# A change to a kernel

A Trainium2 kernel in raw Bass. Each change is traced through the code before it is run; then its result is given, and at the end why.

## The inputs

From the reference program:

~~~python
D_MODEL = 1024
BATCH = 1
SEQ = 512
DEPTH = 2
DEC_BATCH = 1
DEC_SEQ = 64
PAST_LEN = 1024
CHUNK = 64
MIX = D_MODEL
A_HEADS = 8
A_KV_HEADS = 2
A_HEAD_DIM = (MIX // 2) // A_HEADS
WINDOW = 128
WINDOW_CHUNKS = WINDOW // CHUNK
ROPE_THETA = 500000.0
ROPE_DIM = A_HEAD_DIM // 4
M_HEADS = 4
M_HEAD_DIM = (MIX // 2) // M_HEADS
D_FF = 4 * D_MODEL
NORM_EPS = 1e-6
NEG = -1e30
A_Q = A_HEADS * A_HEAD_DIM
A_KV = A_KV_HEADS * A_HEAD_DIM
M_W = M_HEADS * M_HEAD_DIM
IN_COLS = A_Q + 2 * A_KV + 4 * M_W + 2 * M_HEADS
kernel_name = 'hymba_mlstm_swa_sink_streaming_step'
_drawn_inputs = setup_inputs
def setup_inputs(seed: int = 0) -> dict:
    key = jax.random.key(seed)
    ks = jax.random.split(key, 20)
    f32 = jnp.float32
    nrm = lambda k, s: jax.random.normal(k, s, dtype=f32)
    gate_b = jnp.concatenate([
        0.1 * nrm(ks[9], (DEPTH, M_HEADS)),
        jnp.linspace(3.0, 6.0, M_HEADS, dtype=f32)[None, :] + 0.1 * nrm(ks[10], (DEPTH, M_HEADS))], axis=-1)
    return {
        'x_prompt': nrm(ks[0], (BATCH, SEQ, D_MODEL)),
        'x_sample': nrm(ks[1], (DEC_BATCH, DEC_SEQ, D_MODEL)),
        'cache_k': nrm(ks[2], (DEPTH, DEC_BATCH, WINDOW, A_KV_HEADS, A_HEAD_DIM)),
        'cache_v': nrm(ks[3], (DEPTH, DEC_BATCH, WINDOW, A_KV_HEADS, A_HEAD_DIM)),
        'state_C': 0.1 * nrm(ks[4], (DEPTH, DEC_BATCH, M_HEADS, M_HEAD_DIM, M_HEAD_DIM)),
        'state_n': 0.1 * nrm(ks[5], (DEPTH, DEC_BATCH, M_HEADS, M_HEAD_DIM)),
        'state_m': 0.5 * nrm(ks[6], (DEPTH, DEC_BATCH, M_HEADS)),
        'norm1_g': 1.0 + 0.02 * nrm(ks[7], (DEPTH, D_MODEL)),
        'w_in': nrm(ks[8], (DEPTH, D_MODEL, IN_COLS)) * D_MODEL ** -0.5,
        'gate_b': gate_b,
        'attn_sink': 0.5 * nrm(ks[11], (DEPTH, A_HEADS)),
        'mnorm_g': 1.0 + 0.02 * nrm(ks[12], (DEPTH, M_W)),
        'w_out': nrm(ks[13], (DEPTH, MIX, D_MODEL)) * MIX ** -0.5,
        'norm2_g': 1.0 + 0.02 * nrm(ks[14], (DEPTH, D_MODEL)),
        'w_up': nrm(ks[15], (DEPTH, D_MODEL, D_FF)) * D_MODEL ** -0.5,
        'w_down': nrm(ks[16], (DEPTH, D_FF, D_MODEL)) * D_FF ** -0.5,
        'final_g': 1.0 + 0.02 * nrm(ks[17], (D_MODEL,)),
    }
def setup_inputs(seed=0):
    import zlib
    import numpy as np
    out = dict(_drawn_inputs(seed))
    spreads = {}
    factors = {'attn_sink': 8.0, 'mnorm_g': 5.29, 'final_g': 8.245, 'norm2_g': 2.972}
    for name, (base, spread) in spreads.items():
        noise = np.random.default_rng([zlib.crc32(name.encode()), seed]).standard_normal(out[name].shape)
        drawn = base * np.exp(spread * noise) if base else spread * noise
        out[name] = __import__('jax').numpy.asarray(drawn.astype(out[name].dtype))
    for name, factor in factors.items():
        out[name] = (out[name] * factor).astype(out[name].dtype)
    return out
~~~

## The kernel

This version passes the check below. Parts that the changes do not touch are left out, as marked.

~~~python
from contextlib import ExitStack
import concourse.bass as bass
from concourse import mybir
F32 = mybir.dt.float32
F32R = mybir.dt.float32r
ALU = mybir.AluOpType
ACT = mybir.ActivationFunctionType
AX = mybir.AxisListType
P = 128
DM = 1024
KT = DM // P
SEQ, DEC = 512, 64
T = SEQ + DEC
HALF = T // 2
DEPTH = 2
L = 64
NC = T // L
SAMPLE = NC - 1
NP = (NC + 1) // 2
WIN = 128
AH, AG, AD = 8, 2, 64
AJ = AH // AG
MH, MD = 4, 128
AQ, AKV, MW = AH * AD, AG * AD, MH * MD
COL_K, COL_V = AQ, AQ + AKV
COL_MQ = AQ + 2 * AKV
COL_MK, COL_MV, COL_MO = COL_MQ + MW, COL_MQ + 2 * MW, COL_MQ + 3 * MW
COL_GATE = COL_MQ + 4 * MW
FF = 4 * DM
GROUPS = FF // DM
EPS = 1e-6
A_SCALE = float(AD) ** -0.5
K_SCALE = float(MD) ** -0.5
ROPE_DIM = AD // 4
E_TOP, E_LOW = 1e30, 1e-36
PAST = 1024
S_GATE = 0
S_AK, S_AV = 1, 2
S_AQ = 3
S_MK, S_MQ, S_MO, S_MV = 7, 11, 15, 19
S_WOA, S_WOM = 23, 27
S_MLP = 31
SLOTS = S_MLP + GROUPS * 2 * KT
TILES = SLOTS + 8
PAIRS = 1 + (SLOTS - 1) // 2
C_ID, C_ONE, C_COS, C_SIN = 0, 128, 256, 832
C_R = 1408
R_SEL, R_ROW, R_NEG, R_ID = 0, 1024, 1280, 1536
R_COLS = 1664
# ... lines 50 to 67 left out
        for which, base in ((h, 0), (MH + h, 64)):
# ... lines 69 to 76 left out
S_FILL = 6
A_FILL = (9, 3, 1)
P_FILL = (2, 2)
M_FILL = (1, 2)
M_LAST = (1, 0)
def hymba_step(nc, inputs, outs):
# ... lines 83 to 85 left out
    with ExitStack() as ctx:
        def sem(name):
            return ctx.enter_context(nc.semaphore(name))
        base = (nc.sbuf_base + 63) // 64 * 64
        top = [base]
        def place(name, shape, dt=F32, where=None):
            size = 4
            for n in shape[1:]:
                size *= n
            off = top[0] if where is None else where
            if where is None:
                top[0] += (size + 31) // 32 * 32
                assert top[0] <= nc.sbuf_usable_end, (name, top[0] - nc.sbuf_usable_end)
            return nc.alloc_sbuf_tensor_at(name, shape, dt, offset=off)
        x = place("x", [P, KT, T])
        xg = place("xg", [P, KT, T], where=top[0])
        xh = place("xh", [P, KT, T], F32R)
        xl = place("xl", [P, KT, T], F32R)
        hh_off = top[0]
        hid_h = place("hid_h", [P, KT, T], F32R)
        hl_off = top[0]
        hid_l = place("hid_l", [P, KT, T], F32R)
        rstage = place("rstage", [P, R_COLS], where=hl_off)
        upper = 4 * T * 4
        qbd = [place("qbd_a", [P, 2, NC, AG, L], where=hh_off + upper),
               place("qbd_b", [P, 2, NC, AG, L], where=hl_off + upper)]
        z = place("z", [P, 4 * MH, T])
        kT = place("kT", [P, T])
        vT = place("vT", [P, T])
        rms = place("rms", [P, T])
        ssum = place("ssum", [P, T])
        tmp = [place(f"tmp{i}", [P, T]) for i in range(3)]
        sqr = tmp[2]
        stage = place("stage", [P, 2, KT * 2 * P])
        w_hi = place("w_hi", [P, 2, KT * P], F32R)
        w_lo = place("w_lo", [P, 2, KT * P], F32R)
        io = place("io", [P, 2 * P])
        ident, ones = io[:, 0:P], io[:, P:2 * P]
        rconst = place("rconst", [P, R_COLS], F32R)
        bcr = place("bcr", [P, T], F32R)
        ncr = place("ncr", [P, T], F32R)
        acl = place("acl", [P, T + L], F32R)
        gains = place("gains", [P, 56])
        cst = place("cst", [P, 2, MH, MD + 1])
        g9 = place("g9", [P, 6 * 16])
        gT = place("gT", [P, 2, NP * MH])
        small = place("small", [P, 64])
        kout = place("kout", [P, 2, P])
        arena = top[0]
        vwin = place("vwin", [P, NC, P])
        kcT = place("kcT", [P, WIN])
        kraw = place("kraw", [P, WIN])
        vcache = place("vcache", [P, WIN])
        prob = place("prob", [P, AJ, WIN + L])
        pT1 = place("pT1", [P, AJ * P])
        pT2 = place("pT2", [L, AJ * P])
        end = top[0]
        top[0] = arena
        ktok = place("ktok", [P, MH, MD])
        vtok = place("vtok", [P, MH, MD])
        wsv = place("wsv", [P, MH, MD + 1])
        eexp = place("eexp", [P, MH, L])
        sw = place("sw", [P, MH, L])
        qw = place("qw", [P, MH, L])
        nq = place("nq", [P, MH, L])
        dsq = place("dsq", [P, MH, L])
        hsq = place("hsq", [P, MH, L])
        rstd = place("rstd", [P, MH, L])
        top[0] = max(top[0], end)
        cout = place("cout", [P, 2, MH * MD], where=arena)
        def row(i, q=0):
            return z[32 * q:32 * q + MH, 8 + i, :]
        eps_col = small[:, 0:1]
        sink_c = [small[:, 8 + AJ * l:8 + AJ * (l + 1)] for l in range(DEPTH)]
        nsink_c = [small[:, 16 + AJ * l:16 + AJ * (l + 1)] for l in range(DEPTH)]
        bi_c = [small[0:MH, 24 + l:25 + l] for l in range(DEPTH)]
        ms_c = [small[0:MH, 26 + l:27 + l] for l in range(DEPTH)]
        bf_c = [small[32:32 + MH, 24 + l:25 + l] for l in range(DEPTH)]
        att_s = small[:, 32:64]
        def gain(n, k):
            r = 2 * DEPTH if n == 2 * DEPTH else n // 2 + (DEPTH if n % 2 else 0)
            return gains[:, r * KT + k:r * KT + k + 1]
        psum = ctx.enter_context(nc.psum_tensor("psum", [P, 8, 512], F32))
        acc = [psum[:, 2 * i:2 * i + 2, 0:HALF] for i in range(2)]
        two = lambda ap: ap.rearrange("p (a t) -> p a t", a=2)
        s_const = sem("s_const")
        s_xin = [sem(f"s_xin{t}") for t in range(5)]
# ... lines 173 to 177 left out
        s_evac = sem("s_evac")
# ... lines 179 to 187 left out
        s_dve, s_act, s_pool = sem("s_dve"), sem("s_act"), sem("s_pool")
        s_rot = sem("s_rot")
        s_tab = sem("s_tab")
        s_gf, s_g1, s_g2, s_g3, s_g4 = sem("s_gf"), sem("s_g1"), sem("s_g2"), sem("s_g3"), sem("s_g4")
# ... lines 192 to 196 left out
        s_T, s_pt1, s_pt2, s_pv = sem("s_T"), sem("s_pt1"), sem("s_pt2"), sem("s_pv")
        s_aoh, s_ao = sem("s_aoh"), sem("s_ao")
# ... lines 199 to 208 left out
        def tile_of(s):
            return s if s < S_WOA else (S_WOA + 2 * (s - S_WOA) if s < S_MLP else s + 8)
        def end_tile(g):
            return TILES * (g // SLOTS) + tile_of(g % SLOTS + 1)
# ... lines 213 to 217 left out
        def plan_fills(kind, first, end, counts, at_last):
            u = first
            for c in range(NC):
                for i, n in enumerate(at_last if c == SAMPLE else counts):
                    fills[kind, c, i] = (u, min(u + n, end))
                    u = min(u + n, end)
            fills[kind, NC, 0] = (u, end)
# ... lines 225 to 229 left out
        def slots_done(kind, c, i):
            a, b = fills[kind, c, i]
            return range(-(-(a + 1) // 8) - 1, b // 8) if b > a else range(0)
        def tiles_done(kind, c, i):
            return [(u // 8, u % 8 // 4, u % 8 == 7) for u in range(*fills[kind, c, i])
                    if u % 8 == 7 or (u >= 8 * S_WOA and u % 8 == 3)]
        def gate_pieces(c, i):
            done = []
            for cc in range(NC):
                for ii in range(3):
                    ready = 4 * (min(max(fills["a", cc, ii][1] // 8, S_MO), S_MV) - S_MO)
                    now = range(len(done), min(ready, len(done) + 1))
                    done += now
                    if (cc, ii) == (c, i):
                        return [(n // 4, n % 4) for n in now]
            rest = range(len(done), 4 * MH)
            return [(n // 4, n % 4) for n in (rest[2:] if i else rest[:2])]
        def x_ready(n, k):
            if n == 0:
                return (s_x0a if k % 2 else s_x0), k // 2 + 1
            l, second = (n - 1) // 2, n % 2
            return s_evac, TILES * l + (S_WOA + 8 if second else TILES - 8) + k + 1
        def keys(c):
            return WIN + L if c >= 2 else (c + 1) * L
        def n_pt1(l, c):
            return (NC - 1) * l + max(c - 1, 0)
        def n_pt2(l, c):
            return (NC - 1) * l + (c if c < 2 else c - 1)
        def seen(c):
            return slice(0, (c % 2 + 1) * L)
        def ends_pair(c):
            return c % 2 == 1 or c == SAMPLE
        block = ctx.enter_context(nc.Block())
        @block.sync
        def _(sp):
# ... lines 265 to 269 left out
            for l in range(DEPTH):
                for p in range(S_MLP // 2 + 1):
# ... lines 272 to 291 left out
                    else:
                        cols = slice((p % 2) * 4 * P, (p % 2 + 1) * 4 * P)
                        d3 = dst.rearrange("p (k c) -> p k c", k=AJ)
                        if p < 14:
                            for g in range(AG):
                                sp.dma_start(d3[g * AD:(g + 1) * AD], w_out[l, g * AJ * AD:(g + 1) * AJ * AD, cols].rearrange(
                                    "(j p) c -> p j c", p=AD)).then_inc(s_ld[n % 2], 16)
                        else:
                            sp.dma_start(d3, w_out[l, AQ:, cols].rearrange("(k p) c -> p k c", p=P)).then_inc(s_ld[n % 2], 16)
# ... lines 301 to 324 left out
            def link(ins):
                chain[0] += 1
                ins.then_inc(s_pool, 1)
                pool.wait_ge(s_pool, chain[0])
# ... lines 329 to 359 left out
        def _(act):
            chain = [0]
            def link(ins):
                chain[0] += 1
                ins.then_inc(s_act, 1)
                act.wait_ge(s_act, chain[0])
            A = nc.scalar.activation
            zf = z[:, :, :].rearrange("p a t -> p (a t)")
            def split(g):
# ... lines 369 to 375 left out
                if s == 0:
                    act.wait_ge(s_gz, 2)
                    A(w_hi[:, g % 2, :].rearrange("p (k a b) -> p k a b", k=KT, b=32)[:, :, 0:2, 0:MH],
                      stage[:, n % 2, 0:8 * KT].rearrange("p (k a c) -> p k a c", k=KT, a=2), ACT.Copy).then_inc(s_hi, 1)
                    return
                k = KT if s < S_WOA or s >= S_MLP else 4
                A(w_hi[:, g % 2, :].rearrange("p (k c) -> p k c", k=k),
                  stage[:, n % 2, :].rearrange("p (k q c) -> p k q c", k=k, q=2)[:, :, (s + 1) % 2, :],
                  ACT.Copy).then_inc(s_hi, 1)
            def norm_tile(n, k):
                act.wait_ge(*x_ready(n, k))
                A(xh[:, k, :], x[:, k, :], ACT.Copy, scale=gain(n, k)).then_inc(s_xh, 1)
            def rms_of(n):
                act.wait_ge(s_ss, n + 1)
                link(A(two(rms[:]), psum[:, 4:6, 0:HALF], ACT.Ln, bias=eps_col, scale=1.0 / DM))
                link(A(rms[:], rms[:], ACT.Exp, scale=-0.5))
                A(tmp[1][:], rms[:], ACT.Square, scale=0.5 ** 0.5)
                A(two(tmp[0][:]), psum[:, 4:6, 0:HALF], ACT.Identity, bias=eps_col, scale=1.0 / DM).then_inc(s_r0, 1)
# ... lines 394 to 400 left out
            with nc.allow_non_contiguous_dma(reason="a few bytes"):
                for g in range(AG):
                    act.dma_start(small[g * AD:(g + 1) * AD, 8:8 + DEPTH * AJ].rearrange("p (l j) -> p l j", l=DEPTH),
                                  attn_sink[:, g * AJ:(g + 1) * AJ].rearrange("(o l) j -> o l j", o=1).to_broadcast(
                                      [AD, DEPTH, AJ])).then_inc(s_sml, 16)
                act.dma_start(small[0:MH, 24:24 + DEPTH], gate_b[:, 0:MH].rearrange("l h -> h l")).then_inc(s_sml, 16)
                act.dma_start(small[32:32 + MH, 24:24 + DEPTH], gate_b[:, MH:].rearrange("l h -> h l")).then_inc(s_sml, 16)
# ... lines 408 to 410 left out
            def copy_x(k):
                act.wait_ge(s_xT, 3 + k)
                A(x[:, k, 0:SEQ], psum[:, k, :], ACT.Copy).then_inc(s_x0a, 1)
                act.wait_ge(s_x0a, k // 2 + 1)
            for k in range(KT):
# ... lines 416 to 424 left out
            act.wait_ge(s_rc, 16)
            A(rconst[:], rstage[:], ACT.Copy).then_inc(s_rcon, 1)
            for l in range(DEPTH):
                g0 = SLOTS * l
                def load_side():
                    if l == 0:
                        act.wait_ge(s_xT, KT + 2)
                    act.dma_start(z[:, 0:2, :].rearrange("p a t -> p (a t)"), const[:, C_COS:C_COS + 2 * T]).then_inc(s_tab, 16)
                    if l:
                        act.wait_ge(s_cno, 16 * 4 * l)
                    act.dma_start(kraw[:], cache_k[l, 0].rearrange("t g d -> t (g d)")).then_inc(s_cl, 16)
                    act.dma_start(vcache[:], cache_v[l, 0].rearrange("t g d -> t (g d)")).then_inc(s_cl, 16)
                    act.dma_start(pT1[:].rearrange("p (h k) -> p h k", h=MH), state_C[l, 0].rearrange("h v k -> v h k")).then_inc(s_cl, 16)
                load_side()
                split(g0 + 2)
# ... lines 440 to 453 left out
                act.wait_ge(s_set, l + 1)
                A(vwin[:, 0:4, :], psum[:, 4, :].rearrange("p (n c) -> p n c", n=4), ACT.Copy)
                A(vwin[:, 4:8, :], psum[:, 6, :].rearrange("p (n c) -> p n c", n=4), ACT.Copy).then_inc(s_seta, 1)
                act.wait_ge(s_setd, l + 1)
                act.wait_ge(s_seta, l + 1)
                act.dma_start(p_k[l, 0].rearrange("t g d -> t (g d)"), kout[:, 0, :]).then_inc(s_kvo, 16)
                act.dma_start(s_k[l, 0].rearrange("t g d -> t (g d)"), kout[0:DEC, 1, :]).then_inc(s_kvo, 16)
                act.dma_start(p_v[l, 0].rearrange("t g d -> t (g d)"), vwin[:, SAMPLE - 2, :]).then_inc(s_kvo, 16)
                act.dma_start(s_v[l, 0].rearrange("t g d -> t (g d)"), vwin[0:DEC, SAMPLE, :]).then_inc(s_kvo, 16)
                def fill(kind, c, i):
                    for s in slots_done(kind, c, i):
                        split(g0 + s + 2)
                        if S_MO <= s < S_MV:
                            act.wait_ge(s_evac, TILES * l + s + 1)
                            A(z[:, 12 + s - S_MO, :], z[:, 12 + s - S_MO, :], ACT.Exp, scale=-1.0).then_inc(s_moe, 1)
                fill("s", 0, 0)
                for c in range(NC):
                    a, nk = NC * l + c, keys(c)
                    act.wait_ge(s_neg, a + 1)
                    if c or l:
                        act.wait_ge(s_T, a)
                    for j in range(AJ):
                        A(prob[:, j, 0:nk], psum[:, 4 + j // 2, (j % 2) * (WIN + L):(j % 2) * (WIN + L) + nk], ACT.Exp,
                          bias=att_s[:, 4 + j:5 + j], scale=A_SCALE, accum_out=att_s[:, 8 + j:9 + j])
                    act.wait_ge(s_sn, a + 1)
                    A(att_s[:, 16:16 + AJ], att_s[:, 12:12 + AJ], ACT.Exp).then_inc(s_p, 1)
                    if c == 3:
                        act.wait_ge(s_g2, l + 1)
                        A(row(7), row(7), ACT.Exp)
                        A(row(1, 2), row(1, 2), ACT.Exp, scale=-2.0)
                        A(row(5), row(5), ACT.Exp)
                        A(g9[0:MH, 32:32 + NP], g9[0:MH, 32:32 + NP], ACT.Exp).then_inc(s_g3, 1)
                    if c == 4:
                        act.wait_ge(s_g4, l + 1)
                        with nc.allow_non_contiguous_dma(reason="four values"):
                            act.dma_start(p_m[l].rearrange("b h -> h b"), g9[0:MH, NP - 2:NP - 1]).then_inc(s_kvo, 16)
                            act.dma_start(s_m[l].rearrange("b h -> h b"), g9[0:MH, NP - 1:NP]).then_inc(s_kvo, 16)
                    fill("a", c, 0)
                    act.wait_ge(s_T, a + 1)
                    if nk > L:
                        A(pT1[:], psum[:, 6, :], ACT.Copy).then_inc(s_pt1, 1)
                    fill("a", c, 1)
                    act.wait_ge(s_pv, a + 1)
                    o4 = psum[:, 6, :].rearrange("p (j g q) -> p j g q", j=AJ, g=AG)
                    A(hid_h[0:AD, 0:AJ, c * L:(c + 1) * L], o4[0:AD, :, 0, :], ACT.Copy)
                    A(hid_h[AD:P, 0:AJ, c * L:(c + 1) * L], o4[AD:P, :, 1, :], ACT.Copy).then_inc(s_aoh, 1)
                    fill("a", c, 2)
                ch = lambda b, half: psum[:, b, half * MH * L:(half + 1) * MH * L].rearrange("p (h t) -> p h t", h=MH)
                m2, r2 = (tmp[0][:, i * MH * L:(i + 1) * MH * L].rearrange("p (h t) -> p h t", h=MH) for i in range(2))
                def scores_exp(c):
                    q = seen(c)
                    act.wait_ge(s_e, NC * l + c + 1)
                    A(eexp[q], ch(5, 0)[q], ACT.Exp).then_inc(s_ex, 1)
                def token_major(p, dst, arrived, done):
                    r = L if p == NP - 1 else P
                    act.wait_ge(arrived, NP * l + p + 1)
                    A(dst[0:r], psum[0:r, 7, :].rearrange("p (h d) -> p h d", h=MH), ACT.Copy).then_inc(done, 1)
                def finish(c):
                    act.wait_ge(s_hm, NC * l + c + 1)
                    A(hid_h[:, MH:2 * MH, c * L:(c + 1) * L],
                      tmp[2][:, 0:MH * L].rearrange("p (h t) -> p h t", h=MH), ACT.Copy).then_inc(s_hmh, 1)
                act.wait_ge(s_kvo, 16 * 6 * (l + 1))
                scores_exp(0)
                token_major(0, ktok, s_tk, s_kev)
                fill("a", NC, 0)
                fill("p", 0, 0)
                token_major(0, vtok, s_tv, s_vev)
                fill("p", 0, 1)
                for c in range(NC):
                    a = NC * l + c
                    act.wait_ge(s_nd, a + 1)
                    A(z[:, 4:8, c * L:(c + 1) * L], ch(6, 0), ACT.Copy)
                    A(dsq[:], ch(6, 1), ACT.Square, scale=EPS ** 0.5).then_inc(s_dsq, 1)
                    A(hsq[:], ch(6, 0), ACT.Square).then_inc(s_hsq, 1)
                    if c:
                        finish(c - 1)
                    fill("m", c, 0)
                    if c < SAMPLE:
                        scores_exp(c + 1)
                        if c % 2:
# ... lines 534 to 538 left out
                    fill("m", c, 1)
                    if c < SAMPLE and c % 2:
                        token_major((c + 1) // 2, ktok, s_tk, s_kev)
                finish(NC - 1)
# ... lines 543 to 554 left out
                def mlp_split(j, q, m):
                    r = ((q + 2) % 4) // 2
                    act.wait_ge(s_ld[r], landed[PAIRS * l + 16 + r] + 16 * m)
                    act.wait_ge(s_tile, tile_m + j + 1)
                    A(w_hi[:, (g0 + S_MLP + q) % 2, :].rearrange("p (k c) -> p k c", k=KT),
                      stage[:, r, :].rearrange("p (k q c) -> p k q c", k=KT, q=2)[:, :, q % 2, :],
                      ACT.Copy).then_inc(s_hi, 1)
                def up_step(g, i, q):
                    mlp_split(16 * g + 4 * i + q, q, 4 * g + i + (q + 2) // 4)
                    act.wait_ge(s_hh, 8 * GROUPS * l + 8 * g + 4 * i + q + 1)
                    A(hid_h[:, bass.ds(4 * i + q, 1), :], tmp[1][:].rearrange("p (o t) -> p o t", o=1), ACT.Copy).then_inc(s_hidh, 1)
                with act.Fori(0, GROUPS - 1) as g:
                    with act.Fori(0, 2) as i:
# ... lines 568 to 575 left out
                for k in range(KT):
# ... lines 577 to 579 left out
                    else:
                        act.wait_ge(*x_ready(2 * DEPTH, k))
                        A(xg[:, k, :], x[:, k, :], ACT.Copy, scale=gain(2 * DEPTH, k)).then_inc(s_xg, 1)
            act.wait_ge(s_ss, 2 * DEPTH + 1)
            sums = psum[:, 3, 0:5]
# ... lines 585 to 589 left out
            for t in range(5):
                m = P if t < 4 else DEC
                act.wait_ge(s_yt, (5, 6, 7, 8, 10)[t])
                A(zf[0:m, t * DM + 512:(t + 1) * DM], psum[0:m, t % 4, :], ACT.Copy, scale=att_s[0:m, t:t + 1]).then_inc(s_yea, 1)
            act.wait_ge(s_cno, 16 * 4 * DEPTH)
            act.wait_ge(s_kvo, 16 * 6 * DEPTH)
        @block.vector
        def _(dve):
            chain = [0]
            def link(ins):
                chain[0] += 1
                ins.then_inc(s_dve, 1)
                dve.wait_ge(s_dve, chain[0])
            V = nc.vector
            f = lambda ap: ap.bitcast(F32)
            def split(g):
# ... lines 606 to 613 left out
                else:
                    k = KT if s < S_WOA or s >= S_MLP else 4
                    pick = lambda w: w[:, g % 2, :].rearrange("p (k c) -> p k c", k=k)
                    src = stage[:, n % 2, :].rearrange("p (k q c) -> p k q c", k=k, q=2)[:, :, (s + 1) % 2, :]
                V.tensor_tensor(pick(w_lo), src, f(pick(w_hi)), ALU.subtract).then_inc(s_lo, 1)
            def norm_tile(n, k):
                dve.wait_ge(s_xh, KT * n + k + 1)
                V.scalar_tensor_tensor(xl[:, k, :], x[:, k, :], gain(n, k), f(xh[:, k, :]),
                                       ALU.mult, ALU.subtract).then_inc(s_xl, 1)
            def rms_of(n):
                dve.wait_ge(s_r0, n + 1)
                link(V.scalar_tensor_tensor(tmp[1][:], tmp[1][:], -1.0, tmp[0][:], ALU.mult, ALU.mult))
                V.scalar_tensor_tensor(rms[:], tmp[1][:], 1.5, rms[:], ALU.add, ALU.mult).then_inc(s_rms, 1)
                dve.wait_ge(s_rms, n + 1)
# ... lines 628 to 656 left out
            def rotary(l, s, writes):
# ... lines 658 to 660 left out
                if rotated[0]:
                    dve.wait_ge(s_rot, rotated[0])
                rotated[0] += 1
                mask = list(range(32))
# ... lines 665 to 670 left out
                for n, (out, sl) in enumerate(writes):
# ... lines 672 to 674 left out
                    ins = V.tensor_tensor(out, t0, t1, ALU.add)
                ins.then_inc(s_rot, 1)
            for l in range(DEPTH):
                g0, t0 = SLOTS * l, TILES * l
                def plain(s, out, scale=None):
                    t = t0 + tile_of(s)
                    dve.wait_ge(s_tile, t + 1)
                    if scale is None:
                        return V.tensor_tensor(two(out), acc[t % 2], two(rms[:]), ALU.mult).then_inc(s_evac, 1)
                    return V.scalar_tensor_tensor(two(out), acc[t % 2], scale, two(rms[:]), ALU.mult, ALU.mult).then_inc(s_evac, 1)
                def add_x(t, m):
                    dve.wait_ge(s_tile, t + 1)
                    V.tensor_tensor(two(x[:, m, :]), two(x[:, m, :]), acc[t % 2], ALU.add).then_inc(s_evac, 1)
# ... lines 688 to 718 left out
                def gates_sums():
                    dve.wait_ge(s_gf, l + 1)
                    for v in by_pair(row(5)):
                        ins = V.memset(v[:, :, 0:1], 0.0)
                    link(ins)
                    dve.wait_ge(s_g1, l + 1)
                    link(V.tensor_tensor(row(1), row(4, 1), row(3, 1), ALU.subtract))
                    link(V.tensor_tensor_scan(row(2), row(5), row(1), 0.0, ALU.mult, ALU.add))
                    link(V.tensor_tensor(row(3), row(0), row(2), ALU.subtract))
                def gates_maxima():
                    link(V.memset(row(4), 0.0))
                    link(V.tensor_copy(by_pair(row(4))[0][:, 1:, 0:1], last_of(by_pair(row(2))[0])[:, 0:NP - 2]))
                    link(V.tensor_tensor_scan(row(6)[:, 0:SEQ], row(4)[:, 0:SEQ], row(3)[:, 0:SEQ], 0.0, ALU.add, ALU.max))
                    link(V.tensor_tensor_scan(row(6)[:, SEQ:T], row(4)[:, SEQ:T], row(3)[:, SEQ:T], ms_c[l], ALU.add, ALU.max))
                def gates_exponents():
# ... lines 734 to 742 left out
                    for r7, r5, a, big, m, d in zip(by_pair(row(7)), by_pair(row(5)), by_pair(row(3)), by_pair(row(6)), col(1), col(2)):
                        V.tensor_tensor(r7, m.to_broadcast(r7.shape), big, ALU.subtract)
                        V.tensor_tensor(r5, a, last_of(big).to_broadcast(r5.shape), ALU.subtract)
                        ins = V.tensor_tensor(d, m, last_of(big), ALU.subtract)
                    ins.then_inc(s_g2, 1)
                def gates_score_rows():
                    V.tensor_scalar(ncr[0:MH, :], row(6), -1.0, None, ALU.mult)
                    link(V.tensor_copy(acl[0:MH, 0:T], row(3)))
                    V.scalar_tensor_tensor(ncr[32:32 + MH, :], row(6), -1.0, f(ncr[0:MH, :]), ALU.mult, ALU.subtract)
                    V.tensor_tensor(acl[32:32 + MH, 0:T], row(3), f(acl[0:MH, 0:T]), ALU.subtract)
                def gates_parts():
                    dve.wait_ge(s_g3, l + 1)
                    link(V.tensor_scalar(row(1, 2), row(1, 2), EPS, E_TOP, ALU.mult, ALU.min))
                    link(V.tensor_scalar(bcr[64:64 + MH, :], row(1, 2), E_LOW, None, ALU.max))
                    V.scalar_tensor_tensor(bcr[96:96 + MH, :], row(1, 2), E_LOW, f(bcr[64:64 + MH, :]), ALU.max, ALU.subtract)
                    link(V.tensor_copy(bcr[0:MH, :], row(7)))
                    V.tensor_tensor(bcr[32:32 + MH, :], row(7), f(bcr[0:MH, :]), ALU.subtract)
                    V.tensor_tensor(g9[0:MH, 48:48 + MH * NP].rearrange("p (c h) -> p c h", c=NP),
                                    g9[0:MH, 32:32 + NP].rearrange("p (c o) -> p c o", o=1).to_broadcast([MH, NP, MH]),
                                    ident[0:MH, 0:MH].rearrange("p (o h) -> p o h", o=1).to_broadcast([MH, NP, MH]),
                                    ALU.mult).then_inc(s_g4, 1)
                if l:
                    dve.wait_ge(s_cno, 16 * 4 * l)
                dve.wait_ge(s_set, l + 1)
                V.tensor_copy(cst[:, 1, :, 0:MD], psum[:, 5, :].rearrange("p (h v) -> p h v", h=MH))
                V.tensor_copy(vwin[0:L, SAMPLE, :], psum[0:L, 7, 0:P])
                V.tensor_copy(cst[:, 1, :, MD], gains[:, 48 + MH * l:52 + MH * l])
                V.tensor_copy(kout[:, 0, :], psum[:, 7, P:2 * P])
                V.tensor_copy(kout[0:DEC, 1, :], psum[0:DEC, 7, 2 * P:3 * P])
                V.tensor_copy(kcT[:], psum[:, 7, 3 * P:4 * P]).then_inc(s_setd, 1)
                def gate_of(c, i):
                    for h, n in gate_pieces(c, i):
                        zz = z[:, 12 + h, n * T // 4:(n + 1) * T // 4]
                        dve.wait_ge(s_moe, MH * l + h + 1)
                        link(V.tensor_scalar(zz, zz, 1.0, None, ALU.add))
                        link(V.reciprocal(zz, zz))
                        V.tensor_scalar(zz, zz, gains[:, 40 + MH * l + h:41 + MH * l + h], None, ALU.mult).then_inc(s_moz, 1)
                def fill(kind, c, i):
                    for s, m, whole in tiles_done(kind, c, i):
                        if s < S_WOA:
                            tile = s - S_MK + (4 if S_MO <= s < S_MV else -4 if s >= S_MV else 0)
                            plain(s, z[:, tile, :], K_SCALE if s < S_MQ else None)
                        else:
                            add_x(t0 + tile_of(s) + m, 2 * (s - S_WOA) + m)
                        if whole:
                            split(g0 + s + 2)
                fill("s", 0, 0)
                for c in range(NC):
                    a, nk = NC * l + c, keys(c)
                    dve.wait_ge(s_sc, a + 1)
                    for b in range(2):
                        ins = V.tensor_reduce(att_s[:, 2 * b:2 * b + 2],
                                              psum[:, 4 + b, 0:2 * (WIN + L)].rearrange("p (j k) -> p j k", j=2)[:, :, 0:nk],
                                              AX.X, ALU.max)
                    link(ins)
                    V.scalar_tensor_tensor(att_s[:, 4:8], att_s[:, 0:4], -A_SCALE, nsink_c[l], ALU.mult, ALU.min).then_inc(s_neg, 1)
                    dve.wait_ge(s_neg, a + 1)
                    V.tensor_tensor(att_s[:, 12:16], att_s[:, 4:8], sink_c[l], ALU.add).then_inc(s_sn, 1)
                    dve.wait_ge(s_p, a + 1)
                    link(V.tensor_tensor(att_s[:, 20:24], att_s[:, 8:12], att_s[:, 16:20], ALU.add))
                    link(V.reciprocal(att_s[:, 24:28], att_s[:, 20:24]))
                    for j in range(AJ):
                        ins = V.tensor_scalar(prob[:, j, 0:nk], prob[:, j, 0:nk], att_s[:, 24 + j:25 + j], None, ALU.mult)
                    ins.then_inc(s_pn, 1)
                    fill("a", c, 0)
                    gate_of(c, 0)
                    dve.wait_ge(s_T, a + 1)
                    if nk != WIN:
                        V.tensor_copy(pT2[:], psum[0:L, 7, :]).then_inc(s_pt2, 1)
                    fill("a", c, 1)
                    gate_of(c, 1)
                    if c < 5:
                        (gates_sums, gates_maxima, gates_exponents, gates_parts, gates_score_rows)[c]()
                    dve.wait_ge(s_aoh, a + 1)
                    o4 = psum[:, 6, :].rearrange("p (j g q) -> p j g q", j=AJ, g=AG)
                    cs = slice(c * L, (c + 1) * L)
                    V.tensor_tensor(hid_l[0:AD, 0:AJ, cs], o4[0:AD, :, 0, :], f(hid_h[0:AD, 0:AJ, cs]), ALU.subtract)
                    V.tensor_tensor(hid_l[AD:P, 0:AJ, cs], o4[AD:P, :, 1, :], f(hid_h[AD:P, 0:AJ, cs]), ALU.subtract).then_inc(s_ao, 1)
                    if c == 4:
                        dve.wait_ge(s_gt, l + 1)
                        V.tensor_copy(gT[:, 0, 0:(NP - 1) * MH], psum[:, 7, 0:(NP - 1) * MH])
                        V.tensor_copy(gT[0:L, 0, (NP - 1) * MH:NP * MH], psum[0:L, 7, (NP - 1) * MH:NP * MH])
                        V.tensor_copy(gT[:, 1, 0:NP * MH], psum[:, 7, 64:64 + NP * MH]).then_inc(s_gtd, 1)
                    fill("a", c, 2)
                    gate_of(c, 2)
                ch = lambda b, half: psum[:, b, half * MH * L:(half + 1) * MH * L].rearrange("p (h t) -> p h t", h=MH)
                m2, r2 = (tmp[0][:, i * MH * L:(i + 1) * MH * L].rearrange("p (h t) -> p h t", h=MH) for i in range(2))
                hm = tmp[2][:, 0:MH * L].rearrange("p (h t) -> p h t", h=MH)
                def weighted(c):
                    w, q = int(c == SAMPLE), seen(c)
                    dve.wait_ge(s_swp, NC * l + c + 1)
                    dve.wait_ge(s_ex, NC * l + c + 1)
                    ins = V.tensor_tensor(sw[q], ch(4, 0)[q], eexp[q], ALU.mult)
                    if c > 1:
                        link(V.tensor_tensor(qw[:], z[:, 4:8, c * L:(c + 1) * L], ch(4, 1), ALU.mult))
                        dve.wait_ge(s_st, NP * l + c // 2)
                        ins = V.tensor_tensor(nq[:], qw[:], cst[:, w, :, MD:MD + 1].to_broadcast([P, MH, L]), ALU.mult)
                    ins.then_inc(s_sw, 1)
                def low_part(c):
                    dve.wait_ge(s_hmh, NC * l + c + 1)
                    V.tensor_tensor(hid_l[:, MH:2 * MH, c * L:(c + 1) * L], hm, f(hid_h[:, MH:2 * MH, c * L:(c + 1) * L]),
                                    ALU.subtract).then_inc(s_hmd, 1)
                weighted(0)
                gate_of(NC, 0)
# ... lines 847 to 850 left out
                for c in range(NC):
                    a, w = NC * l + c, int(c == SAMPLE)
                    dve.wait_ge(s_dsq, a + 1)
                    dve.wait_ge(s_em, a + 1)
# ... lines 855 to 904 left out
                def mlp_split(j, q):
                    r = ((q + 2) % 4) // 2
                    pick = lambda w: w[:, (slot_m + q) % 2, :].rearrange("p (k c) -> p k c", k=KT)
                    dve.wait_ge(s_hi, slot_m + 3 + j)
                    V.tensor_tensor(pick(w_lo), stage[:, r, :].rearrange("p (k q c) -> p k q c", k=KT, q=2)[:, :, q % 2, :],
                                    f(pick(w_hi)), ALU.subtract).then_inc(s_lo, 1)
                def up_step(g, i, q):
                    j = 16 * g + 4 * i + q
                    n = hid0 + 8 * g + 4 * i + q + 1
                    dve.wait_ge(s_tile, tile_m + 1 + j)
                    V.tensor_tensor(two(tmp[0][:]), acc[(tile_m + q) % 2], two(rms[:]), ALU.mult).then_inc(s_evac, 1)
                    mlp_split(j, q)
                    dve.wait_ge(s_evac, tile_m + 1 + j)
                    V.scalar_tensor_tensor(tmp[1][:], tmp[0][:], 0.0, tmp[0][:], ALU.max, ALU.mult).then_inc(s_hh, 1)
                    dve.wait_ge(s_hidh, n)
                    V.tensor_tensor(hid_l[:, bass.ds(4 * i + q, 1), :], tmp[1][:].rearrange("p (o t) -> p o t", o=1),
                                    f(hid_h[:, bass.ds(4 * i + q, 1), :]), ALU.subtract).then_inc(s_hid, 1)
                with dve.Fori(0, GROUPS - 1) as g:
                    with dve.Fori(0, 2) as i:
# ... lines 924 to 951 left out
        def _(pe):
            M = nc.tensor.matmul
            TR = nc.tensor.transpose
            zf = z[:, :, :].rearrange("p a t -> p (a t)")
            def products(t, lhs, k, first, last, hi_mov, lo_mov):
                ins = None
                for n, (w, mov) in enumerate(((w_hi, hi_mov), (w_hi, lo_mov), (w_lo, hi_mov))):
                    for a in range(2):
                        ins = M(acc[t % 2][:, a, :], lhs(w), mov[:, k, a * HALF:(a + 1) * HALF],
                                start=first and n == 0, stop=last and n == 2)
                return ins
            def sum_squares(n):
                pe.wait_ge(s_sum, n + 1)
                if n == 0:
                    pe.wait_ge(s_sqd, 1)
                    pe.wait_ge(s_x0, KT // 2)
                    pe.wait_ge(s_x0a, KT // 2)
                parts = [ssum[:]] if n else [ssum[:], z[:, 2, :]]
                for a in range(2):
                    for i, part in enumerate(parts):
                        ins = M(psum[:, 4 + a, 0:HALF], ones, part[:, a * HALF:(a + 1) * HALF], start=i == 0,
                                stop=i == len(parts) - 1)
                ins.then_inc(s_ss, 1)
            def unit(l, u):
                s, e = u // 8, u % 8
                g = SLOTS * l + s
                if e == 0:
                    pe.wait_ge(s_lo, g + 1)
                    if s == S_WOA:
                        pe.wait_ge(s_ao, NC * (l + 1))
                    if s == S_WOM:
                        pe.wait_ge(s_hmd, NC * (l + 1))
# ... lines 984 to 1001 left out
            def fill(l, kind, c, i):
                for u in range(*fills[kind, c, i]):
                    unit(l, u)
# ... lines 1005 to 1009 left out
            for t in range(4):
                pe.wait_ge(s_xin[t], 16)
                if t == 3:
                    pe.wait_ge(s_xs, 1)
                    pe.wait_ge(s_par, 5 * 16)
                    TR(psum[:, 7, 0:56], zf[0:56, 5 * DM:5 * DM + P], ident[0:56, 0:56]).then_inc(s_xT, 1)
                for k in range(KT - 1):
                    ins = TR(psum[:, k, t * P:(t + 1) * P], zf[:, t * DM + k * P:t * DM + (k + 1) * P], ident)
# ... lines 1018 to 1020 left out
            for t in range(4):
                ins = TR(psum[:, 7, t * P:(t + 1) * P], zf[:, t * DM + (KT - 1) * P:(t + 1) * DM], ident)
            ins.then_inc(s_xT, 1)
            pe.wait_ge(s_x0, 2)
            pe.wait_ge(s_x0a, 2)
            for l in range(DEPTH):
# ... lines 1027 to 1029 left out
                for u in range(8, 8 * S_MK):
                    unit(l, u)
                pe.wait_ge(s_rot, 5 * l + 1)
                pe.wait_ge(s_evac, TILES * l + S_AV + 1)
                pe.wait_ge(s_cl, 16 * 3 * (l + 1))
                pe.wait_ge(s_rms, 2 * l + 1)
                for n in range(8):
                    TR(psum[:, 4 + n // 4 * 2, (n % 4) * P:(n % 4 + 1) * P], vT[:, n * L:n * L + P], ident)
                for h in range(MH):
                    TR(psum[:, 5, h * P:(h + 1) * P], pT1[:, h * P:(h + 1) * P], ident)
                TR(psum[0:L, 7, 0:P], vT[:, SEQ:T], ident)
                TR(psum[:, 7, P:2 * P], kT[:, SEQ - WIN:SEQ], ident)
                TR(psum[0:DEC, 7, 2 * P:3 * P], kT[:, SEQ:T], ident)
                TR(psum[:, 7, 3 * P:4 * P], kraw[:], ident).then_inc(s_set, 1)
                fill(l, "s", 0, 0)
                pe.wait_ge(s_seta, l + 1)
                pe.wait_ge(s_setd, l + 1)
                pe.wait_ge(s_rot, 5 * (l + 1))
                for c in range(NC):
                    a, nk = NC * l + c, keys(c)
                    for j in range(AJ):
                        out = psum[:, 4 + j // 2, (j % 2) * (WIN + L):(j % 2) * (WIN + L) + nk]
                        q = qbd[j // 2][:, j % 2, c].rearrange("p g q -> p (g q)")
                        if c == SAMPLE:
                            M(out[:, 0:WIN], q, kcT[:], start=True, stop=True)
                            ins = M(out[:, WIN:nk], q, kT[:, SEQ:T], start=True, stop=True)
                        else:
                            ins = M(out, q, kT[:, (c + 1) * L - nk:(c + 1) * L], start=True, stop=True)
                    ins.then_inc(s_sc, 1)
                    fill(l, "a", c, 0)
                    pe.wait_ge(s_pn, a + 1)
                    if c == 5:
                        pe.wait_ge(s_gtd, l + 1)
                    if a:
                        pe.wait_ge(s_ao, a)
                    if n_pt1(l, c):
                        pe.wait_ge(s_pt1, n_pt1(l, c))
                    if n_pt2(l, c):
                        pe.wait_ge(s_pt2, n_pt2(l, c))
                    old = nk // P * P
                    for j in range(AJ):
                        if old:
                            ins = TR(psum[:, 6, j * P:(j + 1) * P], prob[:, j, 0:P], ident)
                        if nk != WIN:
                            ins = TR(psum[0:L, 7, j * P:(j + 1) * P], prob[:, j, old:nk], ident)
                    ins.then_inc(s_T, 1)
                    fill(l, "a", c, 1)
                    if old:
                        pe.wait_ge(s_pt1, n_pt1(l, c) + 1)
                        older = vcache[:] if c == SAMPLE else vwin[:, max(c - 2, 0), :]
                        ins = M(psum[:, 6, :], older, pT1[:], start=True, stop=nk == WIN)
                    if nk != WIN:
                        pe.wait_ge(s_pt2, n_pt2(l, c) + 1)
                        ins = M(psum[:, 6, :], vwin[0:L, c, :], pT2[:], start=not old, stop=True)
                    ins.then_inc(s_pv, 1)
                    if c == 4:
                        pe.wait_ge(s_g4, l + 1)
                        for p in range(NP):
                            r = L if p == NP - 1 else P
                            TR(psum[0:r, 7, p * MH:(p + 1) * MH], row(5)[:, p * P:p * P + r], ident[0:MH, 0:MH])
                        M(psum[:, 7, 64:64 + NP * MH], ones[0:MH, :], g9[0:MH, 48:48 + NP * MH], start=True, stop=True).then_inc(s_gt, 1)
                    fill(l, "a", c, 2)
                sel = lambda i: rconst[:, R_SEL + i * P:R_SEL + (i + 1) * P]
                head = lambda i, h: slice(i * MH * L + h * L, i * MH * L + (h + 1) * L)
                def scores(c):
                    p0 = c // 2 * P
                    own = slice((c % 2) * L, (c % 2 + 1) * L)
                    cs = slice(c * L, (c + 1) * L)
                    if c:
                        pe.wait_ge(s_mx, NC * l + c)
                    M(psum[:, 5, 0:MH * L], rconst[own, R_ID:R_ID + P], rconst[own, R_NEG:R_NEG + MH * L], start=True, stop=False)
                    M(psum[:, 5, 0:MH * L], acl[:, p0:p0 + P], rconst[:, R_ROW:R_ROW + MH * L], start=False, stop=False)
                    for h in range(MH):
                        ins = M(psum[:, 5, head(0, h)], sel(h), ncr[:, cs], start=False, stop=h == MH - 1)
                    ins.then_inc(s_e, 1)
                    if c > 1 and c % 2 == 0:
                        pe.wait_ge(s_nn, NP * l + c // 2)
                    r = L if c == SAMPLE else P
                    for h in range(MH):
                        ins = M(psum[0:r, 4, head(0, h)], z[:, h, p0:p0 + r], z[:, 4 + h, cs], start=True, stop=True)
                    if c > 1:
                        for h in range(MH):
                            ins = M(psum[:, 4, head(1, h)], sel(h), bcr[:, cs], start=True, stop=True)
                    ins.then_inc(s_swp, 1)
                def token_major(p, tile, signal):
                    r = L if p == NP - 1 else P
                    for h in range(MH):
                        ins = TR(psum[0:r, 7, h * MD:(h + 1) * MD], z[:, tile + h, p * P:p * P + r], ident)
                    ins.then_inc(signal, 1)
                pe.wait_ge(s_evac, TILES * l + S_MO)
# ... lines 1120 to 1127 left out
                fill(l, "p", 0, 1)
                pe.wait_ge(s_ao, NC * (l + 1))
                for c in range(NC):
                    a, w, pair = NC * l + c, int(c == SAMPLE), NP * l + c // 2
# ... lines 1132 to 1148 left out
                    M(psum[:, 6, MH * L:2 * MH * L], ones[0:den.shape[0], :], den.rearrange("p h t -> p (h t)"),
                      start=True, stop=True).then_inc(s_nd, 1)
                    if ends_pair(c):
                        pe.wait_ge(s_kev, pair + 1)
                        pe.wait_ge(s_wv, pair + 1)
                        M(psum[:, 4, 0:MD + 1], ktok[q, MH - 1], wsv[q, MH - 1], start=True, stop=True).then_inc(s_nu, 1)
                        for h in range(MH - 1):
                            ins = M(psum[:, 7, h * (MD + 1):(h + 1) * (MD + 1)], ktok[q, h], wsv[q, h], start=True, stop=True)
                        ins.then_inc(s_u, 1)
                    fill(l, "m", c, 0)
                    pe.wait_ge(s_hsq, a + 1)
                    M(psum[:, 6, 0:MH * L], ones, hsq[:].rearrange("p h t -> p (h t)"), start=True, stop=True).then_inc(s_ssm, 1)
                    if c < SAMPLE:
                        scores(c + 1)
# ... lines 1163 to 1171 left out
                for w in range(2):
                    for h in range(MH):
                        TR(psum[:, 6 + w, h * P:(h + 1) * P], cst[:, w, h, 0:MD], ident)
                    TR(psum[0:MH, 4, w * P:(w + 1) * P], cst[:, w, :, MD], ident).then_inc(s_ct, 1)
                fill(l, "m", NC, 0)
                for u in range(8 * S_WOM, 8 * S_MLP):
# ... lines 1178 to 1205 left out
            def turn(t, half, bank):
                m = P if t < 4 else DEC
                for k in range(4):
                    ins = TR(psum[0:m, bank, k * P:(k + 1) * P], xg[:, half * 4 + k, t * P:t * P + m], ident)
                ins.then_inc(s_yt, 1)
# ... lines 1211 to 1230 left out
def norm_rows(g):
    return g.rearrange("l (k p) -> (l k) p", p=P)
_INS = ["x_prompt", "x_sample", "cache_k", "cache_v", "state_C", "state_n", "state_m", "norm1_g", "w_in", "gate_b",
        "attn_sink", "mnorm_g", "w_out", "norm2_g", "w_up", "w_down", "final_g"]
_OUTS = [(1, SEQ, DM), (1, DEC, DM)] + [(DEPTH, 1, WIN, AG, AD)] * 2 + [
    (DEPTH, 1, MH, MD, MD), (DEPTH, 1, MH, MD), (DEPTH, 1, MH)] + [(DEPTH, 1, DEC, AG, AD)] * 2 + [
    (DEPTH, 1, MH, MD, MD), (DEPTH, 1, MH, MD), (DEPTH, 1, MH)]
def kernel(**inputs):
    import numpy as _np
    import concourse.bacc as _bacc
    from concourse.bass_utils import run_bass_kernel_spmd as _run
    nc = _bacc.Bacc("TRN2", target_bir_lowering=False, num_devices=1)
    arrays = {f"in_{name}": _np.ascontiguousarray(inputs[name]) for name in _INS}
    arrays["in_const"] = constants()
    ins = [nc.dram_tensor(name, a.shape, F32, kind="ExternalInput").ap() for name, a in arrays.items()]
    outs = [nc.dram_tensor(f"out_{i}", shape, F32, kind="ExternalOutput").ap() for i, shape in enumerate(_OUTS)]
    hymba_step(nc, ins, outs)
    r = _run(nc, [arrays], core_ids=[0])
    return tuple(r.results[0][f"out_{i}"] for i in range(len(_OUTS)))
~~~

## The check

Each version is built for the chip and then run in the instruction-level simulator with its race detector on. The run must end, and the outputs must be finite and agree with the reference within bounds. A version can fail by a data race, a semaphore race, a deadlock, NaN or inf, wrong values, a read of memory that it has not written, or a refusal by the build. The simulator fills memory that was never written with NaN and refuses most reads of bytes that still belong to an earlier tile.

## Change 1, to the kernel above

~~~diff
--- before.py
+++ after.py
@@ -114,6 +114,7 @@
         vT = place("vT", [P, T])
         rms = place("rms", [P, T])
         ssum = place("ssum", [P, T])
+        tmp_off = top[0]
         tmp = [place(f"tmp{i}", [P, T]) for i in range(3)]
         sqr = tmp[2]
         stage = place("stage", [P, 2, KT * 2 * P])
@@ -136,9 +137,9 @@
         kcT = place("kcT", [P, WIN])
         kraw = place("kraw", [P, WIN])
         vcache = place("vcache", [P, WIN])
-        prob = place("prob", [P, AJ, WIN + L])
         pT1 = place("pT1", [P, AJ * P])
-        pT2 = place("pT2", [L, AJ * P])
+        prob = place("prob", [P, AJ, 2 * P], where=tmp_off)
+        pT2 = place("pT2", [P, AJ * P], where=tmp_off + AJ * 2 * P * 4)
         end = top[0]
         top[0] = arena
         ktok = place("ktok", [P, MH, MD])
@@ -494,9 +495,8 @@
                         A(pT1[:], psum[:, 6, :], ACT.Copy).then_inc(s_pt1, 1)
                     fill("a", c, 1)
                     act.wait_ge(s_pv, a + 1)
-                    o4 = psum[:, 6, :].rearrange("p (j g q) -> p j g q", j=AJ, g=AG)
-                    A(hid_h[0:AD, 0:AJ, c * L:(c + 1) * L], o4[0:AD, :, 0, :], ACT.Copy)
-                    A(hid_h[AD:P, 0:AJ, c * L:(c + 1) * L], o4[AD:P, :, 1, :], ACT.Copy).then_inc(s_aoh, 1)
+                    A(hid_h[:, 0:AJ, c * L:(c + 1) * L], psum[:, 6, 0:AJ * L].rearrange("p (j q) -> p j q", j=AJ),
+                      ACT.Copy).then_inc(s_aoh, 1)
                     fill("a", c, 2)
                 ch = lambda b, half: psum[:, b, half * MH * L:(half + 1) * MH * L].rearrange("p (h t) -> p h t", h=MH)
                 m2, r2 = (tmp[0][:, i * MH * L:(i + 1) * MH * L].rearrange("p (h t) -> p h t", h=MH) for i in range(2))
@@ -766,6 +766,9 @@
                 dve.wait_ge(s_set, l + 1)
                 V.tensor_copy(cst[:, 1, :, 0:MD], psum[:, 5, :].rearrange("p (h v) -> p h v", h=MH))
                 V.tensor_copy(vwin[0:L, SAMPLE, :], psum[0:L, 7, 0:P])
+                V.memset(vwin[L:P, SAMPLE, :], 0.0)
+                V.memset(prob[:, :, L:P], 0.0)
+                V.memset(prob[:, :, WIN + L:2 * P], 0.0)
                 V.tensor_copy(cst[:, 1, :, MD], gains[:, 48 + MH * l:52 + MH * l])
                 V.tensor_copy(kout[:, 0, :], psum[:, 7, P:2 * P])
                 V.tensor_copy(kout[0:DEC, 1, :], psum[0:DEC, 7, 2 * P:3 * P])
@@ -808,16 +811,15 @@
                     gate_of(c, 0)
                     dve.wait_ge(s_T, a + 1)
                     if nk != WIN:
-                        V.tensor_copy(pT2[:], psum[0:L, 7, :]).then_inc(s_pt2, 1)
+                        V.tensor_copy(pT2[:], psum[:, 7, :]).then_inc(s_pt2, 1)
                     fill("a", c, 1)
                     gate_of(c, 1)
                     if c < 5:
                         (gates_sums, gates_maxima, gates_exponents, gates_parts, gates_score_rows)[c]()
                     dve.wait_ge(s_aoh, a + 1)
-                    o4 = psum[:, 6, :].rearrange("p (j g q) -> p j g q", j=AJ, g=AG)
                     cs = slice(c * L, (c + 1) * L)
-                    V.tensor_tensor(hid_l[0:AD, 0:AJ, cs], o4[0:AD, :, 0, :], f(hid_h[0:AD, 0:AJ, cs]), ALU.subtract)
-                    V.tensor_tensor(hid_l[AD:P, 0:AJ, cs], o4[AD:P, :, 1, :], f(hid_h[AD:P, 0:AJ, cs]), ALU.subtract).then_inc(s_ao, 1)
+                    V.tensor_tensor(hid_l[:, 0:AJ, cs], psum[:, 6, 0:AJ * L].rearrange("p (j q) -> p j q", j=AJ),
+                                    f(hid_h[:, 0:AJ, cs]), ALU.subtract).then_inc(s_ao, 1)
                     if c == 4:
                         dve.wait_ge(s_gt, l + 1)
                         V.tensor_copy(gT[:, 0, 0:(NP - 1) * MH], psum[:, 7, 0:(NP - 1) * MH])
@@ -1067,20 +1069,24 @@
                     if n_pt2(l, c):
                         pe.wait_ge(s_pt2, n_pt2(l, c))
                     old = nk // P * P
+                    o4 = psum[:, 6, 0:AJ * L].rearrange("p (j q) -> p j q", j=AJ)
+                    of_group = lambda probs, g: probs[:].rearrange("p (j g q) -> p j g q", j=AJ, g=AG)[:, :, g, :]
                     for j in range(AJ):
                         if old:
                             ins = TR(psum[:, 6, j * P:(j + 1) * P], prob[:, j, 0:P], ident)
                         if nk != WIN:
-                            ins = TR(psum[0:L, 7, j * P:(j + 1) * P], prob[:, j, old:nk], ident)
+                            ins = TR(psum[:, 7, j * P:(j + 1) * P], prob[:, j, old:old + P], ident)
                     ins.then_inc(s_T, 1)
                     fill(l, "a", c, 1)
                     if old:
                         pe.wait_ge(s_pt1, n_pt1(l, c) + 1)
                         older = vcache[:] if c == SAMPLE else vwin[:, max(c - 2, 0), :]
-                        ins = M(psum[:, 6, :], older, pT1[:], start=True, stop=nk == WIN)
+                        for g in range(AG):
+                            ins = M(o4[g * AD:(g + 1) * AD], older[:, g * AD:(g + 1) * AD], of_group(pT1, g), start=True, stop=nk == WIN)
                     if nk != WIN:
                         pe.wait_ge(s_pt2, n_pt2(l, c) + 1)
-                        ins = M(psum[:, 6, :], vwin[0:L, c, :], pT2[:], start=not old, stop=True)
+                        for g in range(AG):
+                            ins = M(o4[g * AD:(g + 1) * AD], vwin[:, c, g * AD:(g + 1) * AD], of_group(pT2, g), start=not old, stop=True)
                     ins.then_inc(s_pv, 1)
                     if c == 4:
                         pe.wait_ge(s_g4, l + 1)
~~~

### Trace

1. The hunks in order:
   - (a) `tmp_off` records the offset of `tmp[0]`.
   - (b) `prob` becomes [P,4,256] at `tmp_off`, `pT2` becomes [P,512] at `tmp_off + 4096`, and `pT1` moves down in the arena.
   - (c) ACT copies the attention result from bank 6, columns 0:256, in one instruction.
   - (d) DVE adds three memsets: `vwin[L:P, SAMPLE]`, `prob[:, :, 64:128]` and `prob[:, :, 192:256]`.
   - (e) The `pT2` copy takes 128 partitions, and the `hid_l` subtraction becomes one instruction.
   - (f) PE transposes a full 128 columns into bank 7 and splits each value matmul by group. No semaphore count changes.

2. Space. `tmp` is 3 × 2304 = 6912 bytes. `prob` takes 0..4096 and `pT2` 4096..6144, so both fit. The attention side of the arena was 4608+1536+3072+2048+2048 = 13312 bytes and is now 8192. The mLSTM side is 2048+2048+2080+7×1024 = 13344 and sets `top[0]` through `max`, so growth is nil.

3. The new place of `pT1`. It covers arena bytes 6144..8192, where `wsv` (4096..6160), `eexp` (6176..7200) and `sw` (7200..8224) lie. Can the mLSTM writers arrive while PE still reads `pT1` of chunk 8? ACT writes `eexp` only after its own `act.wait_ge(s_pv, a + 1)`, which follows that matmul. DVE writes `sw` after `s_aoh`, which ACT sends after `s_pv`. The last bytes of `wsv` used to lie over `prob`, and its body over `vcache`, which the same chunk 8 matmul reads. The writer of `wsv` is in left-out lines; its `vtok` input comes from ACT after `s_pv`. In layer 1 the state_C DMA into `pT1` waits for `s_cno` 64, which follows layer 0's state transposes and so its mLSTM reads. Closed on the printed lines.

4. Who else uses the `tmp` bytes during attention?
   - `rms_of`: ACT writes `tmp[0]` and `tmp[1]`. DVE reads them and waits on `s_rms`, all before the tiles are scaled.
   - Squares use `sqr = tmp[2]`. PE waits on `s_sum` before `sum_squares`, ACT on `s_ss`, DVE on `s_r0`. That sum is finished before attention.
   - `x` changes next at `add_x` for S_WOA, and PE's unit there waits for `s_ao` ≥ NC*(l+1), after the last chunk.
   - `plain` writes straight to `z`, `gate_of` works in `z`, and the printed gate functions use rows, `g9`, `ncr`, `acl` and `bcr`. `gates_exponents` and Pool's lines are partly left out.

5. After attention, `m2`/`r2` reuse `tmp[0]` and `hm` reuses `tmp[2]`, over the old `pT2`. PE read `pT2` of chunk 8 before `s_pv` 9; ACT then sends `s_aoh`, and DVE waits for it. PE reads `prob` still earlier, before `s_T`. mLSTM work begins behind those waits. Closed for ACT and DVE.

6. Memsets against rotary. Rotary appears to use `tmp` as scratch `t0`, `t1`; its body is partly left out. PE's `s_set` waits only for `s_rot` ≥ 5l+1, so the DVE wait on `s_set` does not prove the fifth rotary complete. Its last `V.tensor_tensor(out, t0, t1, ALU.add)` may be the only earlier instruction still holding those bytes, as a read. The memsets are on the same engine, behind two tensor_copy instructions and a memset of `vwin`. The Trainium skill's VectorE page calls the queue strict FIFO and measures staleness for a read after a write; one intervening op removed it. Here the hazard is a write after a read, with at least three instructions between. The opening `dve.wait_ge(s_rot, rotated[0])` in rotary shows that its scratch was once guarded explicitly, so this place keeps some risk. ACT's first write to `prob` waits for `s_neg`, behind `s_sc`, which PE sends after `s_rot` ≥ 5(l+1), so that one is ordered.

7. Coverage of `prob`.
   - c=0: nk=64, old=0. PE reads columns 0:128; ACT and DVE wrote 0:64, and 64:128 is memset zero.
   - c=1: nk=128. Only `pT1` is used; columns 0:128 are all written. ACT first waits `s_T` ≥ a, so chunk 0's read is finished.
   - c=2: nk=192, old=128. Columns 128:256 are read; 192:256 is zero and no exponential reaches it.
   - c=8 has the same shape. Layer 1 repeats the memsets after the MLP has dirtied `tmp`.

   The memsets precede the `s_setd` increment on DVE's queue, and PE and ACT consume `prob` only after later DVE signals. Closed.

8. Coverage of `vwin[:, c]` with K=128. For c=0..7 PE transposes `vT[:, n*L:n*L+P]`; n=7 ends at 576 = T. All 128 partitions are written by ACT before `s_seta`. Rows 64:128 hold finite values multiplied by zero rows of `pT2`. For c=8, rows 0:64 come from bank 7 and rows 64:128 from the memset. Layer 1's memset lies over `wsv` and runs after `dve.wait_ge(s_cno, 64)`. The partition start 64 with 64 rows is a quadrant boundary.

9. Bank 7. The transposes now write partitions 64:128 as well. Could they meet the setup copies of `kout` and `kcT`? PE waited for `s_setd`. Earlier `pT2` copies are covered by `s_pt2` at n_pt2: 0 at c=0, 1 at c=1 and c=2, 2 at c=3. At c=4 the gate transposes follow PE's wait for that chunk's `s_pt2`, and c=5 waits for `s_gtd`. Closed.

10. Bank 6. Transposes fill 512 columns; ACT copies `pT1` and signals `s_pt1`; only then do the matmuls overwrite columns 0:256. Does the second group's start clear the first group's bits? The Trainium skill's PSUM page gives the zero region as bank × written quadrants. g=0 writes quadrants 0,1 and g=1 writes 2,3. They are separate, so the later start=False matmuls add properly. At c=0 start is `not old`, true for both groups; at c=1 stop is true for both.

11. Shapes and values. `of_group` gives [128,4,64] with step 128; output `o4[g*64:(g+1)*64]` is [64,4,64], N=256. Stationary is 128×64. Row g*64+d, column (j,q) carries what the old diagonal pick `o4[..., g, :]` gave. ACT's copy and DVE's subtraction read that layout after `s_pv` and `s_aoh`, and DVE reads one PSUM operand. The next chunk's bank 6 transposes wait on `s_ao`.

12. No printed line gives a certain fault. The riskiest new access is the `prob` memset over rotary's scratch, closed by DVE's in-order queue and the instructions between rather than by a semaphore. Pool's left-out use of `tmp` is a smaller risk. The forecast is a pass; a data race there would be the first failure otherwise.

Verdict before the run: it passes the check (chance of passing: 70 in 100).

### Result

The version failed with a data race.

~~~text
RaceCondition: Single-core race (core 0)
WRITE(prob_85) without proper synchronization with prior op READ(tmp0_63) which is DVE instruction #70, but this WRITE is only synchronized with DVE instructions through #69.
Prior Instruction I-2205 : DVE TensorTensor wait:S[s_evac]>=7 out=[dt.float32@qbd_b_57_set+1152:[[2304, 64], [128, 9], [1, 64]]] in=[dt.float32@tmp0_63_set:[[576, 64], [1, 576]], dt.float32@tmp1_64_set:[[576, 64], [1, 576]]] op=AluOpType.add 
Current Instruction I-2213 : DVE Memset out=[dt.float32@prob_85_set+64:[[1024, 128], [256, 4], [1, 64]]] mode=Const constant=0 
Prior Instruction Traceback:
  File
~~~

## Trying a fix

Step 6 names this pair: the `prob` memset (I-2213, `prob_85`) over rotary's last scratch use (I-2205, DVE #70, a READ of `tmp0_63`), synchronized only through #69. Queue order does not satisfy the check; the memsets need rotary's own completion count, `s_rot`.

~~~diff
--- before.py
+++ after.py
@@ -768,4 +768,5 @@
                 V.tensor_copy(vwin[0:L, SAMPLE, :], psum[0:L, 7, 0:P])
                 V.memset(vwin[L:P, SAMPLE, :], 0.0)
+                dve.wait_ge(s_rot, rotated[0])
                 V.memset(prob[:, :, L:P], 0.0)
                 V.memset(prob[:, :, WIN + L:2 * P], 0.0)
~~~

`rotated[0]` counts the rotaries already issued on DVE, and each one's last add increments `s_rot`, so the wait covers every read of `tmp0` and `tmp1` and cannot wait for later work. Both `prob` memsets stand behind it, and later writers of `prob` and `pT2` follow PE's own `s_rot` wait. No count or space changes. The remaining risk is a second race that this one hid, such as a left-out Pool line using `tmp`. Chance of passing: 86 in 100.

The patched version passed the check.

The pass confirms that a wait on `s_rot` before the `prob` memsets closes the race; the patched version was not run on a chip. It cures the fault and keeps the whole change, giving up only the overlap of those memsets, and of the DVE work queued behind them, with rotary's tail. The first try's "rotary's last scratch use" is likely false: element 1152 of `qbd_b` is the group-0 write, and `for n, (out, sl) in enumerate(writes)` likely adds group 1 afterwards.

## Why change 1 failed

The deciding rule comes from the message: DVE program order alone does not order a later write after an earlier read for the checker. A completion count that DVE has waited for does, and rotary's final increment comes after its reads.

Before the change `prob` lay in the arena, apart from `tmp`, so no attention write met rotary's scratch.

Harm on a chip is unclear. The skill pages give DVE a strict FIFO and a drain between ops, and two copies and the `vwin` memset intervene, so harm looks unlikely. They measure read-after-write staleness, not this order.

The trace in hindsight. Step 6 found the place and noted that PE's `s_set` waits only for `s_rot` ≥ 5l+1. It then leaned on the strict FIFO and on the instructions between, and step 12 ranked that as closing the access. A measurement about read-after-write was stretched to a write-after-read, without a check that the race detector accepts queue order.

The printed code pointed the other way. Rotary opens with `dve.wait_ge(s_rot, rotated[0])`, a DVE wait on DVE's own semaphore; `link` does the same after chained ops, and `dve.wait_ge(s_neg, a + 1)` waits on a count that DVE itself raised. The new writes to rotary's scratch had no such wait until the patched version.

Step 6 also credited "strict FIFO" to the VectorE page; the TensorE and PSUM pages say it. Step 7's "Closed" covered contents and later readers, not the bytes' earlier readers.

To carry over. When a buffer is moved onto another's scratch bytes, find the last reads and writes under the old name and the wait that proves them complete before the first new write, even when both are on VectorE; the checker here did not accept queue order, even with several instructions between.
